# A change to a kernel

A Trainium2 kernel in raw Bass. Each change is traced through the code before it is run; then its result is given, and at the end why.

## The inputs

From the reference program:

~~~python
D_MODEL = 1024
BATCH = 1
SEQ = 256
DEPTH = 2
DEC_BATCH = 8
DEC_SEQ = 8
PAST_LEN = 1024
PAGE_SIZE = 128
H_A = 6
H_B = 6
H_C = 4
N_HEADS_TOT = H_A + H_B + H_C
D_HEAD = D_MODEL // N_HEADS_TOT
D_MIX = N_HEADS_TOT * D_HEAD
D_C = D_HEAD // 2
H_IDX = 8
D_IDX = D_HEAD
TOPK_MAX = 256
DIL_CFG = ((128, 1), (512, 4), (2048, 16))
A_WIN = 2048
N_BUCKETS = 32
MAX_DIST = 128
D_FF = 4 * D_MODEL
Q_BLOCK = 128
DN_ALPHA = (2 * DEPTH) ** 0.25
DN_BETA = (8 * DEPTH) ** -0.25
LN_EPS = 1e-5
PROJ_SIZES = (H_A * D_HEAD, H_A * D_HEAD, H_A * D_HEAD,
              H_B * D_HEAD, H_B * D_HEAD, H_B * D_HEAD,
              H_IDX * D_IDX, D_IDX, H_IDX,
              H_C * 2 * D_C, H_C * 2 * D_C, H_C * 2 * D_C)
N_IN = sum(PROJ_SIZES)
kernel_name = 'hybrid_dilated_dsa_diff_decoder'
~~~

The reference program's inputs, by name, type and shape:

~~~text
x_prompt: float32 [1, 256, 1024]
x_sample: float32 [8, 8, 1024]
cache_a_k: float32 [2, 8, 1024, 6, 64]
cache_a_v: float32 [2, 8, 1024, 6, 64]
cache_b_k: float32 [2, 80, 128, 6, 64]
cache_b_v: float32 [2, 80, 128, 6, 64]
cache_b_ik: float32 [2, 80, 128, 64]
cache_c_k: float32 [2, 80, 128, 4, 2, 32]
cache_c_v: float32 [2, 80, 128, 4, 64]
page_table: int32 [8, 8]
c_prompt: float32 [1, 1024]
c_sample: float32 [8, 1024]
rel_bias: float32 [32, 16]
w_ada_mix: float32 [2, 1024, 3072]
b_ada_mix: float32 [2, 3072]
w_in: float32 [2, 1024, 3656]
lam: float32 [2, 4, 32]
subln_g: float32 [2, 64]
w_o: float32 [2, 1024, 1024]
ln1_g: float32 [2, 1024]
ln1_b: float32 [2, 1024]
w_ada_mlp: float32 [2, 1024, 3072]
b_ada_mlp: float32 [2, 3072]
w_up: float32 [2, 1024, 4096]
w_down: float32 [2, 4096, 1024]
ln2_g: float32 [2, 1024]
ln2_b: float32 [2, 1024]
~~~

## The kernel

This version passes the check below. Parts that the changes do not touch are left out, as marked.

~~~python
import math
from contextlib import ExitStack
import numpy as np
import concourse.bass as bass
from concourse import mybir
F32 = mybir.dt.float32
BF16 = mybir.dt.bfloat16
I32 = mybir.dt.int32
ALU = mybir.AluOpType
ACT = mybir.ActivationFunctionType
AX_X = mybir.AxisListType.X
ds = bass.ds
P = 128
D = 1024
KD = D // P
DEPTH = 2
TP = 256
NB = 8
NT = 8
TS = NB * NT
T = TP + TS
# ... lines 22 to 33 left out
NCOND = 1 + NB
TOPK_P = min(256, TP // 4)
TOPK_S = min(256, L // 4)
ALPHA = (2 * DEPTH) ** 0.25
# ... lines 38 to 45 left out
ADA_T, V_T, FEAT_T, WO_T, UP_T, DOWN_T = 24, 8, 20, 8, 32, 32
# ... lines 47 to 91 left out
PARTS = {9: 4, 10: 5, 12: 6, 13: 7}
# ... lines 93 to 95 left out
MIXOUT = [some("wo", l, 0, WO_T) for l in range(DEPTH)]
MLP = [mlp_tiles(l) for l in range(DEPTH)]
STREAM = FIRST + [t for l in range(DEPTH) for t in (*(INDEX[l] if l == 0 else []), *PROJ[l], *RINGED[l], *MIXOUT[l], *GAP[l],
# ... lines 99 to 124 left out
class Signal:
    def __init__(self, sem, per, depth=0, each=1):
        self.sem, self.per, self.each, self.spare = sem, per, each, depth * each
    def done(self, l, n):
        return (l * self.per + n + 1) * self.each + self.spare
    def free(self, l, n):
        return (l * self.per + n + 1) * self.each
# ... lines 132 to 138 left out
def item(n):
    qt, g = n % 2, (6, 0, 1, 2, 7, 3, 4, 5)[n // 2]
    return qt, g, (P if qt == 0 else TP), (2 if g < 6 else 4)
def repeat(ap, n):
    return bass.AP(ap.tensor, ap.offset, [*[list(x) for x in ap.ap], [0, n]])
def program(nc, a, out):
    ctx = ExitStack()
    with ctx:
        def sb(name, shape, dt=F32):
            return ctx.enter_context(nc.sbuf_tensor(name, shape, dt))
        def sem(name):
            return ctx.enter_context(nc.semaphore(name))
        xT = sb("xT", [P, KD, T])
        hT = sb("hT", [P, KD, T])
# ... lines 153 to 156 left out
        pbias = sb("pbias", [P, H, TP])
        sbias = [sb(f"sbias{e}", [P, L]) for e in range(2)]
        ring = sb("ring", [P, RING, KD, P])
        wkibuf = sb("wki", [P, KD * (P + HI)])
        wki = wkibuf[:, :].rearrange("p (k m) -> p k m", k=KD)
        acc = wkibuf[:, 0:2 * T].rearrange("p (e t) -> p e t", e=2)
        big = sb("big", [P, 2 * SLOT])
        kv = big[:, :].rearrange("p (s w) -> p s w", s=2)
        k_in, v_in = ([kv[:, s, at:at + A_W].rearrange("p (j w) -> p j w", j=NPG) for s in range(2)] for at in (K_AT, V_AT_))
        ck_in, cv_in = ([kv[:, s, at:at + NPG * P].rearrange("p (j w) -> p j w", j=NPG) for s in range(2)]
                        for at in (CK_AT, CV_AT))
        uT = big[:, 0:FF // P * T].rearrange("p (m t) -> p m t", t=T)
        adarow = sb("adarow", [P, 512])
        PTi = adarow
        onehot = big[0:34, 0:NDIST]
        distb = big[:, 2048:2048 + NDIST]
        qs = sb("qs", [P, 2, P])
        qi = sb("qi", [P, PAIRS, 2, HI * NT])
        wall = sb("wall", [P, PAIRS, TS])
        rnew = sb("rnew", [P, PAIRS * NT])
        S = sb("S", [P, 2, L])
        znew = sb("znew", [P, 2 * (TS - NT) + NT])
        ptbuf = sb("ptbuf", [P, 9 * P])
        PT = ptbuf[:, :].rearrange("p (j r) -> p j r", j=9)
        osb = sb("osb", [P, P])
        workbuf = sb("workbuf", [P, 2 * WIDTH])
        work, scores = workbuf[:, 0:WIDTH], workbuf[:, WIDTH:2 * WIDTH]
        low, high = slice(0, TS), slice(TS, P)
        ahead = [x.rearrange("p (k m) -> p k m", k=KD)
                 for m in range(6) for x in (big[:, KD * P * (4 + m):KD * P * (5 + m)],
                                             zT[:, :, :].rearrange("p z t -> p (z t)")[:, KD * P * m:KD * P * (m + 1)])]
        spare = [big[:, FF // P * T + KD * P * m:FF // P * T + KD * P * (m + 1)].rearrange("p (k m) -> p k m", k=KD)
                 for m in range(4)]
        more = [[x[:, KD * P * m:KD * P * (m + 1)].rearrange("p (k m) -> p k m", k=KD) for m in range(4)]
                for x in (big[:, 6 * KD * P:], zT[:, :, :].rearrange("p z t -> p (z t)"))]
        index = [x.rearrange("p (k m) -> p k m", k=KD)
                 for whole in (oT[:, :, :].rearrange("p k t -> p (k t)"), vp[:, :, :].rearrange("p e d -> p (e d)"))
                 for x in (whole[:, 0:KD * P], whole[:, KD * P:2 * KD * P])]
# ... lines 195 to 200 stand in the diff
              for x in (*(big[:, FF // P * T + PAST * s:FF // P * T + PAST * s + PAST] for s in range(6)),
                        workbuf, ptbuf)]
        sel = sb("sel", [P, WIDTH], BF16)
        ranks = sb("ranks", [P, TOPK_S])
        bound = sb("bound", [P, 2])
        psc = sb("psc", [P, 384])
        psel = sb("psel", [P, 384], BF16)
        adaT = sb("adaT", [P, 2 * DEPTH, 24, NCOND])
        par_all = sb("par_all", [P, DEPTH, NPAR])
        gain = sb("gain", [P, KD, NCOND])
        shift = sb("shift", [P, KD, NCOND])
        sq = sb("sq", [P, 2, T])
        rstd = sb("rstd", [P, T])
        tmp = sq[:, 0, :]
        ident = sb("ident", [P, P])
        ident16 = sb("ident16", [P, P], BF16)
        onesd = sb("onesd", [P, P])
        oneshd = sb("oneshd", [P, P])
        zscale = sb("zscale", [P, NZ])
        cT = sb("cT", [P, KD, NCOND])
        sgm = sb("sgm", [P, KD, NCOND])
        cz = sb("cz", [P, KD, G])
        relb = sb("relb", [34, H])
        relrep = sb("relrep", [34, P])
        rep = sb("rep", [HI, 2 * HI * NT])
        tmask = sb("tmask", [2 * HI * NT, TS])
        selB = sb("selB", [P, NB, G], BF16)
        turnO = sb("turnO", [P, 4 * 2 * NT])
        ismap1 = sb("ismap1", [P, 2])
        epsc = sb("epsc", [P, 1])
        smask = sb("smask", [TS, NT])
        lamb = S[:, 0, 0:DEPTH * 4 * DC].rearrange("p (l a d) -> p l a d", l=DEPTH, a=4)
        lp = S[:, 1, 0:DEPTH * 2 * DC].rearrange("p (e d) -> p e d", d=DC)
        ls = sb("ls", [P, DEPTH * 2])
        cmask = sb("cmask", [P, TP])
        ptab = sb("ptab", [1, NB * NPG], I32)
# ... lines 237 to 243 left out
        psel_at = [TP, 0]
        dist_s = nc.dram_tensor("dist_sample", [REP * H, NDIST], F32, kind="Internal").ap()
        psf = ctx.enter_context(nc.psum_tensor("psf", [P, 8 * 512], F32))
        bank = [psf[:, 512 * i:512 * i + 512] for i in range(8)]
# ... lines 248 to 280 left out
        tile_used = sem("tile_used")
# ... lines 282 to 303 left out
        sel_set = Signal(sem("sel_set"), 1)
        q_set = Signal(sem("q_set"), UNITS)
        u_s = Signal(sem("u_s"), UNITS, 2, each=4)
        u_logit = Signal(sem("u_logit"), UNITS, 1)
        u_exp = Signal(sem("u_exp"), UNITS)
        u_tp = Signal(sem("u_tp"), UNITS, 1)
        u_tset = Signal(sem("u_tset"), UNITS, 1)
        u_nset = Signal(sem("u_nset"), UNITS)
        u_o = Signal(sem("u_o"), UNITS, 1, each=4)
        u_oset = Signal(sem("u_oset"), UNITS)
        u_ot = Signal(sem("u_ot"), UNITS)
        u_out = Signal(sem("u_out"), UNITS, 1)
        i_s = Signal(sem("i_s"), ITEMS, each=2)
        i_logit = Signal(sem("i_logit"), ITEMS, 1)
        i_exp = Signal(sem("i_exp"), ITEMS)
        i_p = Signal(sem("i_p"), ITEMS)
        i_tp = Signal(sem("i_tp"), ITEMS, 1)
        i_tset = Signal(sem("i_tset"), ITEMS)
        i_o = Signal(sem("i_o"), ITEMS, 1)
        i_out = Signal(sem("i_out"), ITEMS, 1)
        gn_sq = Signal(sem("gn_sq"), 2)
        gn_ps = Signal(sem("gn_ps"), 2)
        gn_std = Signal(sem("gn_std"), 2)
        gn_set = Signal(sem("gn_set"), 2)
        res_set = Signal(sem("res_set"), 2 * KD)
        ln_sq = Signal(sem("ln_sq"), 2 * KD)
        ln_acc = Signal(sem("ln_acc"), 2 * (KD - 1), 2)
        ln_m = Signal(sem("ln_m"), 2)
        ln_mm = Signal(sem("ln_mm"), 2)
        ln_msq = Signal(sem("ln_msq"), 2)
        ln_var = Signal(sem("ln_var"), 2)
        ln_std = Signal(sem("ln_std"), 2)
        ln_n = Signal(sem("ln_n"), 2 * KD)
        ln_x = Signal(sem("ln_x"), 2 * KD, 1)
        index_ps = sem("index_ps")
# ... lines 339 to 344 stand in the diff
        up_ps = Signal(sem("up_ps"), 4)
        up_relu = Signal(sem("up_relu"), FF // P, 2)
        up_set = Signal(sem("up_set"), FF // P, 2)
        block = ctx.enter_context(nc.Block())
        begin = [(ident[:], a["ident"]), (par_all[:, :, 0:P_NLAM], a["params"])]
        first = [(relb[0:32, :], a["rel_bias"]), (relb[32:34, :], a["relrows"]), (onehot, a["onehot"]),
                 (S[:, 0, 0:DEPTH * 4 * DC], a["lam"].to_broadcast([P, DEPTH * 4 * DC])),
                 (ismap1[:], a["ismap1"]), (zscale[:], a["zscale"])]
        consts = [(ident16[:], a["ident16"]), (onesd[:], a["onesd"]), (oneshd[:], a["oneshd"]),
                  (rep[:], a["rep"]), (tmask[:], a["tmask"]), (selB[0:TS], a["selB"]), (selB[TS:P], a["selB"]),
                  (turnO[3 * G:, 6 * NT:], a["sumC"][0:G, 0:2 * NT]), (cmask[:], a["cmask"]), (smask[:], a["smask"])]
        N_BEGIN = 16 * len(begin)
        N_FIRST = 16 * len(first)
        N_CONST = 16 * len(consts)
        N_DIST = 16 * (HA + HB + 2 * HC + P // REP)
        UNIT = [Unit(n) for n in range(UNITS)]
        def used(t):
            return PLACE[t] + 1
        DIST = ((0, 512), (512, 1024), (1024, NDIST))
        def dist_ps_at(c):
            u0, u1 = DIST[c]
            return bank[(0, 1, 3)[c]][:, 0:u1 - u0]
        def in_bank(m):
            return bank[(2, 5, 6, 7)[m]]
        def feat_bank(n):
            return bank[1 - n % 2]
        def late_bank(i):
            return bank[5 if i else 3]
        def gn_bank(c):
            return bank[(4, 2)[c]]
        def v_bank(g, tt):
            return (0, 1, 5, 6)[2 * g + tt]
        def up_bank(m):
            return bank[(5, 6, 0, 1)[m] if m < 4 else 6 + m % 2]
        def wo_bank(m):
            return bank[(5, 6, 0, 1)[m % 4]]
# ... lines 381 to 398 left out
        def _(sp):
            def load(t):
                kind, l, i = t
                r = ring_at(t)
                if r >= RING:
                    sp.wait_ge(tile_used, used(RINGS[r - RING]))
                k0 = 3 if kind == "wo" and i in parts else 0
# ... lines 406 to 421 left out
            def load_pages(l, at, pool, w0, dst, signal, which=range(NPG)):
                for j in which:
# ... lines 424 to 435 left out
            def load_c(l, u, at, half, which=range(NPG)):
                load_pages(l, at, a["pool_cv" if half else "pool_ck"], P * u.second, (ck_in, cv_in)[half][u.s],
                           (ld_ck, ld_cv)[half][u.s], which)
            row = NDIST
            def load_bias(n):
# ... lines 441 to 451 left out
                else:
                    p0 = n - HA - HB - 2 * HC
                    sp.dma_start(pbias[p0:P:P // REP],
                                 bass.AP(dist_s.tensor, DIST0 - P - p0, [[H * NDIST - P // REP, REP], [row, H], [1, TP]])
# ... lines 456 to 461 left out
            sp.dma_start(xT[:], a["x"]).then_inc(ld_x, 16)
# ... lines 463 to 466 left out
            for l in range(DEPTH):
# ... lines 468 to 522 left out
                for u in UNIT[:-2]:
                    if u.n == len(LATE) - 1:
                        sp.wait_ge(tile_used, used(MID[l][-1]))
                        for m in PARTS.values():
                            sp.dma_start(parts[m].rearrange("p k m -> p (k m)"),
# ... lines 528 to 541 left out
                for t in MIXOUT[l][:RING]:
# ... lines 543 to 553 left out
                for t in MIXOUT[l][RING:] + GAP[l]:
# ... lines 555 to 586 left out
            for k in range(1, KD, 2):
# ... lines 588 to 591 left out
                sp.dma_start(out["y"][:, k - 1:k + 1, :], xT[:, k - 1:k + 1, :]).then_inc(st_y, 16)
# ... lines 593 to 596 left out
        def _(pool):
# ... lines 598 to 605 left out
            def modulate_sample(scale, add, k):
                hs = hT[:, k, TP:T].rearrange("p (b t) -> p b t", t=NT)
                pool.tensor_tensor(hs, xT[:, k, TP:T].rearrange("p (b t) -> p b t", t=NT),
                                   repeat(scale[:, k, 1:NCOND], NT), ALU.mult)
                pool.drain()
                pool.tensor_tensor(hs, hs, repeat(add[:, k, 1:NCOND], NT), ALU.add).then_inc(h_sample.sem, 1)
            pool.wait_ge(ld_x, 16)
            for k in range(0, KD, 2):
                if k % 4 == 0:
                    pool.wait_ge(ada_set, 2 + k // 2)
                hs = hT[:, k:k + 2, TP:T].rearrange("p k (b t) -> p k b t", t=NT)
                pool.tensor_tensor(hs, xT[:, k:k + 2, TP:T].rearrange("p k (b t) -> p k b t", t=NT),
                                   repeat(adaT[:, 0, KD + k:KD + k + 2, 1:NCOND], NT), ALU.mult)
                pool.drain()
                pool.tensor_tensor(hs, hs, repeat(adaT[:, 0, k:k + 2, 1:NCOND], NT), ALU.add).then_inc(h_sample.sem, 2)
            for l in range(DEPTH):
# ... lines 622 to 627 left out
                for half in range(2):
                    q = slice(64 * half, 64 * half + 64)
                    for s in range(2):
                        tokens = zT[q, QI:QI + 4, TP:T].rearrange("p c (i s t) -> p s i c t", s=2, t=NT)
# ... lines 632 to 635 left out
                for u in UNIT:
                    pool.wait_ge(z_set.sem, z_set.done(l, MADE_AT[QB + 2 if u.second else QC]))
                    pool.wait_ge(u_s.sem, u_s.free(l, u.n))
                    t0 = TP + NT * u.b
# ... lines 640 to 654 left out
        def _(act):
# ... lines 656 to 661 left out
            act.activation(sgm[:], cT[:], ACT.Exp, scale=-1.0).then_inc(sig_exp, 1)
            def ada_out(t):
                n = ada_group(t)
                act.wait_ge(tile_used, used(t))
# ... lines 666 to 692 left out
            for l in range(DEPTH):
                if l:
                    act.wait_ge(st_state, 48 * l)
                def feature(m, ps):
# ... lines 697 to 700 left out
                    else:
                        act.wait_ge(tile_used, used(("feat", l, m)))
                    act.activation(zT[:, m, :], ps[:, 0:T], ACT.Copy, scale=zscale[:, m:m + 1]).then_inc(z_set.sem, 1)
# ... lines 704 to 713 left out
                act.activation(zT[0:HI, WI, :], bank[0][DH:KIWI, 0:T], ACT.Copy, scale=float(HI) ** -0.5
                               ).then_inc(z_set.sem, 1)
                def dots(n):
                    w = P if n < HI else TP
# ... lines 718 to 743 left out
                for t in PROJ[l]:
# ... lines 745 to 756 left out
                    if kind == "v" and i % 4 == 3:
                        g = i // 4
                        act.wait_ge(tile_used, used(t))
# ... lines 760 to 802 left out
                def place_outputs(u):
                    act.wait_ge(u_ot.sem, u_ot.done(l, u.n))
                    t0 = TP + NT * u.b
# ... lines 806 to 812 left out
                def root(c):
                    act.wait_ge(gn_ps.sem, gn_ps.done(l, c))
                    act.activation(sq[:, c, :], gn_bank(c)[:, 0:T], ACT.Sqrt, bias=epsc[:]).then_inc(gn_std.sem, 1)
# ... lines 816 to 836 left out
                    if NB <= u.n + 2 < UNITS:
                        act.wait_ge(u_o.sem, u_o.done(l, u.n))
                        load_c_values(UNIT[u.n + 2], was)
                    for k in slots[1:]:
                        exp_item(k)
                root(0)
                root(1)
                def squares(j, k):
                    act.wait_ge(res_set.sem, res_set.done(l, KD * j + k))
                    act.wait_ge(ln_acc.sem, ln_acc.free(l, (KD - 1) * j + k) if k < KD - 1
                                else ln_acc.done(l, (KD - 1) * j + k - 2))
                    act.activation(sq[:, k % 2, :], xT[:, k, :], ACT.Square).then_inc(ln_sq.sem, 1)
                def norm(j):
                    act.wait_ge(ln_m.sem, ln_m.done(l, j))
                    act.activation(rstd[:], mean_bank(j)[:, 0:T], ACT.Square).then_inc(ln_msq.sem, 1)
                    if j == 1 and l + 1 == DEPTH:
                        act.activation(hT[:, 0, :], mean_bank(j)[:, 0:T], ACT.Copy, scale=-1.0).then_inc(ln_mean, 1)
                    act.wait_ge(ln_var.sem, ln_var.done(l, j))
                    act.activation(rstd[:], rstd[:], ACT.Sqrt, bias=epsc[:]).then_inc(ln_std.sem, 1)
                    if j == 0 and GAP[l]:
                        ada_out(GAP[l][3])
                    if j == 1 and GAP2[l]:
                        ada_out(GAP2[l][3])
                    if j == 0 or l + 1 < DEPTH:
                        for k in range(KD):
                            act.wait_ge(ln_n.sem, ln_n.done(l, KD * j + k))
                            act.activation(hT[:, k, 0:TP], xT[:, k, 0:TP], ACT.Identity, scale=gain[:, k, 0:1],
                                           bias=shift[:, k, 0:1]).then_inc(h_prompt.sem, 1)
                        ada_out((MORE, MORE2)[j][l][3])
                    for k in range(KD if j == 0 or l + 1 < DEPTH else 6):
                        if j == 0 or l + 1 < DEPTH:
                            act.wait_ge(h_prompt.sem, h_prompt.done(l + j, KD * (1 - j) + k))
                            act.wait_ge(h_sample.sem, h_sample.done(l + j, KD * (1 - j) + k))
                        else:
                            act.wait_ge(ln_n.sem, ln_n.done(l, KD * j + k))
# ... lines 872 to 879 stand in the diff
                    if kind == "up":
                        if m < 4:
                            act.wait_ge(up_ps.sem, up_ps.done(l, m))
                        else:
                            act.wait_ge(tile_used, used(t))
                        act.wait_ge(up_set.sem, up_set.free(l, m))
                        act.activation(sq[:, m % 2, :], up_bank(m)[:, 0:T], ACT.Relu).then_inc(up_relu.sem, 1)
                    elif kind == "down":
                        if m % 4 == 3:
                            squares(1, m // 4)
                    elif m % 4 == 3:
                        ada_out(t)
                norm(1)
        @block.tensor
        def _(pe):
            for signal in (u_s, u_tp, u_o, i_tp, i_o, sc_ps):
                pe.sem_inc(signal.sem, signal.spare)
            def slot_of(t):
                r = ring_at(t)
                pe.wait_ge(ld_w[r % RING], 16 * (r // RING) + 16)
                return r % RING
            def wide(tile, kk):
                return tile.rearrange("p (e b) m -> p e (b m)", e=2)[:, kk, :]
            def h_wait(l, j, k):
                pe.wait_ge(h_prompt.sem, h_prompt.done(l, KD * j + k))
                pe.wait_ge(h_sample.sem, h_sample.done(l, KD * j + k))
            def chunk(t, ps, rhs):
                s = slot_of(t)
                for k in range(KD):
                    ins = pe.matmul(ps[:, 0:T], ring[:, s, k, :], rhs[:, k, :], start=k == 0, stop=k == KD - 1)
                ins.then_inc(tile_used, 1)
            def ada_tile(t):
                n, i = ada_group(t), t[2] % 4
                if i == 0 and n:
                    pe.wait_ge(ada_row, n)
# ... lines 915 to 928 left out
                ins.then_inc(tile_used, 1)
# ... lines 930 to 937 left out
            def sums(l, j):
                pe.wait_ge(ln_acc.sem, ln_acc.done(l, (KD - 1) * (j + 1) - 1))
                pe.matmul(mean_bank(j)[:, 0:T], onesd[:], acc[:, 0, :], start=True, stop=False)
                pe.matmul(square_bank(j)[:, 0:T], onesd[:], acc[:, 1, :], start=True, stop=False)
                pe.wait_ge(res_set.sem, res_set.done(l, KD * j + KD - 1))
                pe.matmul(mean_bank(j)[:, 0:T], onesd[:], xT[:, KD - 1, :], start=False, stop=True).then_inc(ln_m.sem, 1)
                pe.wait_ge(ln_sq.sem, ln_sq.done(l, KD * j + KD - 1))
                pe.matmul(square_bank(j)[:, 0:T], onesd[:], sq[:, (KD - 1) % 2, :], start=False, stop=True
                          ).then_inc(ln_mm.sem, 1)
            def part_of_queries(m, t, ks):
                s = slot_of(t)
                for k in ks:
                    if m == 0:
                        h_wait(0, 0, k)
                    ins = pe.matmul(in_bank(m)[:, 0:T], ring[:, s, k, :], hT[:, k, :], start=k == 0, stop=k == KD - 1)
# ... lines 953 to 966 left out
            for l in range(DEPTH):
                if l == 0:
                    for m, q in enumerate(INDEX[l]):
                        part_of_queries(m, q, range(KD // 2, KD)).then_inc(tile_used, 1)
# ... lines 971 to 973 left out
                else:
                    for m in range(4):
                        pe.wait_ge(ld_index[m], 16 * l)
                    for k in range(KD):
# ... lines 978 to 980 left out
                        for m in range(4):
                            ins = pe.matmul(in_bank(m)[:, 0:T], index[m][:, k, :], hT[:, k, :], start=k == 0, stop=k == KD - 1)
# ... lines 983 to 987 left out
                for k in range(KD):
                    ins = pe.matmul(bank[0][0:KIWI, 0:T], wki[:, k, DH:DH + KIWI], hT[:, k, :], start=k == 0, stop=k == KD - 1)
                ins.then_inc(z_ps.sem, 1)
                def prompt_dots(n):
                    qt, h = n // HI, n % HI
                    w = P if qt == 0 else TP
# ... lines 994 to 1016 left out
                def beside(n):
                    d = n - START[l]
                    if n == 0:
# ... lines 1020 to 1026 left out
                        pe.matmul(bank[7][:, 64:128], rep[:], zT[0:HI, WI, TP:T], start=True, stop=True
# ... lines 1028 to 1033 left out
                    if d == 0:
                        for i in range(PAIRS):
                            for s in range(2):
                                t0 = TP + NT * (2 * i + s)
# ... lines 1038 to 1057 left out
                def logits(u):
# ... lines 1059 to 1064 left out
                    t0 = TP + NT * u.b
# ... lines 1066 to 1123 left out
                def item_logits(n):
                    qt, g, w, maps = item(n)
                    pe.wait_ge(i_logit.sem, i_logit.free(l, n))
                    for i, at in enumerate(PARTS):
# ... lines 1128 to 1167 left out
                def mix_out(m, *ks):
                    s = slot_of(MIXOUT[l][m])
                    for k in ks:
                        ins = pe.matmul(wo_bank(m)[:, 0:T], ring[:, s, k, :], oT[:, AT_O[k], :],
                                        start=k == (3 if m in parts else 0), stop=k == KD - 1)
                    return ins
                def part_out(n):
                    pe.wait_ge(i_logit.sem, i_logit.done(l, SLOTS[n][0]))
                    pe.wait_ge(ld_parts, 16 * len(PARTS) * (l + 1))
                    for k in range(3):
                        ins = pe.matmul(bank[5][:, 0:T], parts[PARTS[n]][:, k, :], oT[:, AT_O[k], :], start=k == 0, stop=k == 2)
                    ins.then_inc(part_ps.sem, 1)
                def part_of_late(i, ks):
# ... lines 1181 to 1185 left out
                    for k in ks:
                        ins = pe.matmul(late_bank(i)[:, 0:T], tile[:, k, :], hT[:, k, :], start=k == 0, stop=k == KD - 1)
                    return ins
                def head_sums(c):
                    pe.wait_ge(gn_sq.sem, gn_sq.done(l, c))
                    pe.matmul(gn_bank(c)[:, 0:T], oneshd[:], sq[:, c, :], start=True, stop=True).then_inc(gn_ps.sem, 1)
                turned, made = turned if l else None, 0
                for t in PROJ[l]:
# ... lines 1194 to 1198 left out
                    if kind == "feat":
# ... lines 1200 to 1205 left out
                        chunk(t, feat_bank(made), hT)
                    else:
# ... lines 1208 to 1215 left out
                        for kk in range(2):
                            first, last = s + kk == 0, s == 3 and kk == 1
                            for h in range(2):
                                pe.matmul(bank[7][TS * h:TS * h + TS, 0:256], hT[:, 2 * s + kk, TP:T],
                                          wide(ring[:, slot], kk)[:, 256 * h:256 * h + 256], start=first, stop=last)
                        for kk in range(2):
                            first, last = s + kk == 0, s == 3 and kk == 1
                            for tt in range(2):
                                ins = pe.matmul(bank[v_bank(g, tt)], hT[:, 2 * s + kk, P * tt:P * tt + P],
                                                wide(ring[:, slot], kk), start=first, stop=last)
                        ins.then_inc(tile_used, 1)
# ... lines 1227 to 1233 left out
                chunk(MID[l][0], late_bank(0), hT)
                for u in UNIT[:-1]:
# ... lines 1236 to 1248 left out
                    if u.n in PARTS:
                        part_out(u.n)
                    if u.n + 1 < len(LATE):
# ... lines 1252 to 1255 left out
                        part_of_late(i, range(KD // 2, KD)).then_inc(late_ps.sem if i in HOMED else tile_used, 1)
# ... lines 1257 to 1284 left out
                for m in range(4):
                    mix_out(m, 6, 7).then_inc(tile_used, 1)
                for m in range(4, KD):
                    pe.wait_ge(res_set.sem, res_set.done(l, m - 4))
                    mix_out(m, *range(3 if m in parts else 0, KD)).then_inc(tile_used, 1)
# ... lines 1290 to 1296 left out
                for k in range(KD):
# ... lines 1298 to 1300 left out
                    for m in range(4):
                        ins = pe.matmul(up_bank(m)[:, 0:T], spare[m][:, k, :], hT[:, k, :], start=k == 0, stop=k == KD - 1)
                        if k == KD - 1:
                            ins.then_inc(up_ps.sem, 1)
                for t in MLP[l][4:]:
                    kind, _, i = t
                    if kind == "up":
                        pe.wait_ge(up_relu.sem, up_relu.free(l, i))
                        chunk(t, up_bank(i), hT)
                    elif kind == "down":
# ... lines 1311 to 1313 left out
                        if q == 0 and m >= 2:
                            pe.wait_ge(res_set.sem, res_set.done(l, KD + m - 2))
# ... lines 1316 to 1319 left out
                        ins.then_inc(tile_used, 1)
# ... lines 1321 to 1335 left out
            for k in range(2, KD):
                pe.matmul(less_bank(k)[:, 0:T], ident[:], xT[:, k, :], start=True, stop=False)
                pe.matmul(less_bank(k)[:, 0:T], ident[:], hT[:, 0, :], start=False, stop=True).then_inc(ln_less, 1)
        @block.vector
        def _(dve):
            for signal in (pd_acc, u_logit, u_out, i_logit, i_out, up_set, ln_acc):
                dve.sem_inc(signal.sem, signal.spare)
            dve.wait_ge(sig_exp, 1)
            dve.tensor_scalar(sgm[:], sgm[:], 1.0, None, ALU.add)
# ... lines 1345 to 1348 left out
            dve.tensor_tensor(cz[:, :, 0:NCOND], cT[:], sgm[:], ALU.mult).then_inc(silu_done, 1)
            dve.wait_ge(ld_begin, N_BEGIN)
            def ada_add(t):
# ... lines 1352 to 1354 left out
                to = adaT[:, 2 * l + j, 4 * q:4 * q + 4, :]
                groups = bank[4].rearrange("p (c g n) -> p c n g", c=4, g=4)[:, :, 0:NCOND, :]
                b0 = P_ADA + 24 * j + 4 * q
                dve.tensor_reduce(to, groups, AX_X, ALU.add)
                dve.drain()
                bias = repeat(par_all[:, l, b0:b0 + 4], NCOND)
                if q < 2:
                    ins = dve.tensor_tensor(to, to, bias, ALU.add)
                else:
                    ins = dve.scalar_tensor_tensor(to, to, 1.0, bias, ALU.add, ALU.add)
                ins.then_inc(ada_set, 1)
            def first_h(*ks):
                for k in ks:
                    dve.tensor_scalar(hT[:, k, 0:TP], xT[:, k, 0:TP], adaT[:, 0, KD + k, 0:1], adaT[:, 0, k, 0:1],
                                      ALU.mult, ALU.add).then_inc(h_prompt.sem, 1)
# ... lines 1370 to 1372 left out
            dve.wait_ge(ld_x, 16)
            first_h(0, 1, 2, 3)
            ada_add(FIRST[11])
            ada_add(FIRST[15])
            dve.drain()
            first_h(4, 5, 6, 7)
            dve.wait_ge(ld_first, N_FIRST)
            dve.tensor_copy(relrep[:].rearrange("k (r h) -> k r h", h=H),
                            bass.AP(relb[:].tensor, relb[:].offset, [list(relb[:].ap[0]), [0, P // H], [1, H]])
                            ).then_inc(rel_again, 1)
            dve.tensor_tensor(lp.rearrange("p (l e) d -> p l e d", e=2), lamb[:, :, 0::2, :], lamb[:, :, 1::2, :],
                              ALU.mult)
            dve.drain()
            dve.tensor_reduce(ls[:], lp, AX_X, ALU.add).then_inc(lam_sum, 1)
            for c, (u0, u1) in enumerate(DIST):
                dve.wait_ge(dist_ps, c + 1)
                dve.tensor_copy(distb[:, u0:u1], dist_ps_at(c)).then_inc(dist_sb, 1)
            dve.wait_ge(lam_exp, 1)
            for l in range(DEPTH):
                nlam = par_all[:, l, P_NLAM:P_NLAM + 1]
                dve.tensor_tensor(nlam, ls[:, 2 * l + 1:2 * l + 2], ls[:, 2 * l:2 * l + 1], ALU.subtract)
                dve.drain()
                dve.tensor_scalar(nlam, nlam, -LAM_INIT[l], None, ALU.add)
                sub = par_all[:, l, P_SUB:P_SUB + 1]
                dve.tensor_scalar(sub, sub, 1.0 - LAM_INIT[l], None, ALU.mult)
                dve.drain()
                dve.scalar_tensor_tensor(par_all[:, l, P_COEF:P_COEF + 1], nlam, ismap1[:, 0:1], ismap1[:, 1:2],
                                         ALU.mult, ALU.add)
                dve.drain()
                dve.memset(par_all[0:3 * G, l, P_COEF:P_COEF + 1], 1.0)
            dve.wait_ge(zeroed, 2)
            heads = ident[:, 0:3 * G].rearrange("p (c r) -> p c r", r=G)[:, :, 0:2 * NT]
            dve.tensor_copy(turnO[:, 0:6 * NT].rearrange("p (c r) -> p c r", r=2 * NT), heads)
            def gated(l, j, m, ps):
                g = adaT[:, 2 * l + j, 2 * KD + m, :]
                dve.tensor_scalar(rstd[:, 0:TP], ps[:, 0:TP], g[:, 0:1], None, ALU.mult)
# ... lines 1409 to 1414 stand in the diff
                dve.drain()
                if j == 0 and m in parts:
                    dve.tensor_tensor(x, x, rstd[:], ALU.add).then_inc(res_set.sem, 1)
                else:
                    dve.scalar_tensor_tensor(x, x, ALPHA, rstd[:], ALU.mult, ALU.add).then_inc(res_set.sem, 1)
# ... lines 1420 to 1432 stand in the diff
                dve.tensor_tensor(gain[:], ada[:, KD:2 * KD, :], repeat(par_all[:, l, at:at + KD], NCOND), ALU.mult)
                dve.tensor_tensor(shift[:], ada[:, KD:2 * KD, :], repeat(par_all[:, l, at + KD:at + 2 * KD], NCOND),
                                  ALU.mult)
                dve.drain()
                dve.tensor_tensor(shift[:], shift[:], ada[:, 0:KD, :], ALU.add)
                dve.drain()
            def norm(l, j):
                def less_mean(*ks):
                    for k in ks:
                        dve.tensor_tensor(xT[:, k, :], xT[:, k, :], mean_bank(j)[:, 0:T], ALU.subtract)
                last = j == 1 and l + 1 == DEPTH
                def scaled(*ks):
                    for k in ks:
                        dve.tensor_tensor(xT[:, k, :], xT[:, k, :], rstd[:], ALU.mult).then_inc(ln_n.sem, 1)
                def sample_first():
                    hs = hT[:, 0, TP:T].rearrange("p (b t) -> p b t", t=NT)
                    dve.drain()
                    dve.tensor_tensor(hs, xT[:, 0, TP:T].rearrange("p (b t) -> p b t", t=NT),
                                      repeat(gain[:, 0, 1:NCOND], NT), ALU.mult)
                    dve.drain()
                    dve.tensor_tensor(hs, hs, repeat(shift[:, 0, 1:NCOND], NT), ALU.add).then_inc(h_sample.sem, 1)
                dve.wait_ge(ln_mm.sem, ln_mm.done(l, j))
                dve.wait_ge(ln_msq.sem, ln_msq.done(l, j))
                dve.tensor_tensor(rstd[:], square_bank(j)[:, 0:T], rstd[:], ALU.subtract).then_inc(ln_var.sem, 1)
                if last:
                    dve.wait_ge(ln_mean, 1)
                    for k in range(2):
                        dve.tensor_tensor(xT[:, k, :], xT[:, k, :], hT[:, 0, :], ALU.add)
                else:
                    less_mean(0, 1)
                dve.wait_ge(ln_std.sem, ln_std.done(l, j))
                dve.reciprocal(rstd[:], rstd[:])
                dve.drain()
                scaled(0)
                if last:
                    scaled(1)
                    for k in range(2, KD):
                        dve.wait_ge(ln_less, k - 1)
                        dve.tensor_tensor(xT[:, k, :], less_bank(k)[:, 0:T], rstd[:], ALU.mult).then_inc(ln_n.sem, 1)
                    dve.drain()
                    for k in range(6, KD):
                        g = P_LN + 2 * KD * j + k
                        dve.tensor_scalar(xT[:, k, :], xT[:, k, :], par_all[:, l, g:g + 1], par_all[:, l, g + KD:g + KD + 1],
                                          ALU.mult, ALU.add).then_inc(ln_y, 1)
# ... lines 1477 to 1493 left out
            def rank():
# ... lines 1495 to 1502 left out
                dve.tensor_scalar(other, holds, 0.5, -TAKEN, ALU.is_lt, ALU.mult)
                dve.drain()
                dve.tensor_tensor_reduce(out=other, in0=other, in1=ranks[:], scale=1.0, scalar=-TAKEN, op0=ALU.add,
                                         op1=ALU.min, accum_out=bound[:, 0:1])
                dve.drain()
                dve.scalar_tensor_tensor(holds, ranks[:], bound[:, 0:1], holds, ALU.is_equal, ALU.mult)
                dve.drain()
                dve.tensor_reduce(bound[:, 1:2], holds, AX_X, ALU.add)
# ... lines 1511 to 1513 left out
            def select_count():
                dve.tensor_tensor_scan(work, sel[:], sel[:], 0.0, ALU.add, ALU.max)
                dve.drain()
            def select():
                dve.scalar_tensor_tensor(work, work, bound[:, 1:2], sel[:], ALU.is_le, ALU.mult)
                dve.drain()
                dve.scalar_tensor_tensor(work, scores, bound[:, 0:1], work, ALU.is_gt, ALU.add)
                dve.drain()
                dve.tensor_scalar(sel[:], work, 0.5, FAR, ALU.is_lt, ALU.mult).then_inc(sel_set.sem, 1)
            for l in range(DEPTH):
# ... lines 1524 to 1527 left out
                for e in range(2):
# ... lines 1529 to 1531 left out
                    ins = dve.tensor_tensor(
                        bass.AP(first.tensor, first.offset, [list(first.ap[0]), [TS + 2 * NT, PAIRS], [1, NT]]),
                        own(bank[7][q, 64:128]), own(tmask[q, :]), ALU.mult)
                ins.then_inc(wi_set.sem, 1)
                dve.drain()
                def weigh(n):
                    qt, h = n // HI, n % HI
                    w, at = (P, psel_at[0]) if qt == 0 else (TP, psel_at[1])
                    dve.wait_ge(pd_relu.sem, pd_relu.done(l, n))
                    dve.scalar_tensor_tensor(psc[:, at:at + w], S[:, n % 4 // 2, 256 * (n % 2):256 * (n % 2) + w],
                                             wiq[:, qt, h:h + 1],
                                             cmask[:, TP - w:TP] if h == 0 else psc[:, at:at + w], ALU.mult, ALU.add
                                             ).then_inc(pd_acc.sem, 1)
                    dve.drain()
                blocks = [(psel_at[0], P), (psel_at[1], TP)]
# ... lines 1547 to 1553 left out
                def read_logits(u):
# ... lines 1555 to 1557 left out
                    dve.tensor_tensor_reduce(out=S[:, 0, :], in0=psf[:, 0:L], in1=sbias[u.second][:], scale=1.0,
                                             scalar=-3e38, op0=ALU.add, op1=ALU.max, accum_out=mx[:, u.s, 0:1])
                    dve.drain()
                    dve.tensor_scalar(nmx[:, u.s, 0:1], mx[:, u.s, 0:1], -1.0, None, ALU.mult).then_inc(u_logit.sem, 1)
                turned, made, taken = MORE2[l - 1][3] if l else None, 0, 0
                for t in PROJ[l]:
# ... lines 1564 to 1567 left out
                    if made == START[l] + PAIRS:
# ... lines 1569 to 1571 left out
                        dve.tensor_tensor(work[high, HALF:WIDTH], bank[7][0:TS, 256:256 + NT], smask[:], ALU.add
# ... lines 1573 to 1588 left out
                def read_outputs(u):
                    dve.wait_ge(u_o.sem, u_o.done(l, u.n))
                    dve.tensor_tensor(rs[:, u.s, 0:1], sm[:, u.s, 0:1], sm[:, u.s, 1:2], ALU.add)
# ... lines 1592 to 1594 left out
                    dve.tensor_scalar(osb[:], bank[3][:, 0:P], rs[:, u.s, 0:1], par_all[:, l, P_COEF:P_COEF + 1],
                                      ALU.mult, ALU.mult).then_inc(u_oset.sem, 1)
                def place_outputs(u):
                    dve.wait_ge(u_ot.sem, u_ot.done(l, u.n))
                    t0 = TP + NT * u.b
# ... lines 1600 to 1605 left out
                def item_read(n):
# ... lines 1607 to 1610 left out
                    for m in range(maps):
                        head = 2 * g + m if g < 6 else HA + HB + 2 * (g - 6) + m // 2
                        dve.tensor_tensor_reduce(out=S[:, 1, w * m:w * m + w],
                                                 in0=bank[5 + m % 2][:, w * (m // 2):w * (m // 2) + w],
                                                 in1=pbias[:, head, TP - w:TP], scale=1.0, scalar=-3e38, op0=ALU.add,
                                                 op1=ALU.max, accum_out=mxi[:, m:m + 1])
                    dve.drain()
                    dve.tensor_scalar(nmxi[:, 0:maps], mxi[:, 0:maps], -1.0, None, ALU.mult).then_inc(i_logit.sem, 1)
                def item_scale(n):
# ... lines 1620 to 1624 left out
                    for m in range(0, maps, 1 if g < 6 else 2):
                        ins = dve.tensor_scalar(of(m), of(m), rsi[:, m:m + 1], None, ALU.mult)
                    if g >= 6:
                        dve.tensor_scalar(rsi[:, 1:maps:2], rsi[:, 1:maps:2], par_all[:, l, P_NLAM:P_NLAM + 1], None, ALU.mult)
                        dve.drain()
                        for m in range(0, maps, 2):
                            ins = dve.scalar_tensor_tensor(of(m), of(m + 1), rsi[:, m + 1:m + 2], of(m), ALU.mult, ALU.add)
# ... lines 1632 to 1639 left out
                def head_squares(c):
                    o = oT[:, 3 + 4 * c, :]
                    dve.tensor_tensor(sq[:, c, :], o, o, ALU.mult).then_inc(gn_sq.sem, 1)
                def head_norm(c):
                    o = oT[:, 3 + 4 * c, :]
                    dve.wait_ge(gn_std.sem, gn_std.done(l, c))
                    dve.reciprocal(sq[:, c, :], sq[:, c, :])
                    dve.drain()
                    dve.scalar_tensor_tensor(o, o, par_all[:, l, P_SUB:P_SUB + 1], sq[:, c, :], ALU.mult, ALU.mult
# ... lines 1649 to 1661 left out
                def part_residual(i, m):
                    x = xT[:, m, :]
# ... lines 1664 to 1668 left out
                    dve.scalar_tensor_tensor(x, x, ALPHA, rstd[:], ALU.mult, ALU.add)
                early = taken
                for u in UNIT[:-1]:
# ... lines 1672 to 1681 left out
                    if n + 1 >= len(LATE):
                        item_out(slots[0] - 1)
                        item_scale(slots[0])
                        if n in PARTS:
                            part_residual(list(PARTS).index(n), PARTS[n])
                        place_outputs(u)
                    else:
                        item_scale(slots[0])
                        if n not in PLACED_BY_ACT:
                            item_out(slots[0] - 1)
                            if n == NB - 2:
                                select_count()
                            place_outputs(u)
                    for k in slots[1:]:
                        turned_item(k - 1)
                        item_read(k)
                        item_scale(k)
                        item_out(k - 1)
                    upto = min(TOPK_S // 8, early + 3 * (n + 1))
                    while taken < upto:
                        take8(taken)
                        taken += 1
                    if n == NB - 3:
                        rank()
                    if n == NB - 2:
                        select()
                    for _ in range(TAKES.get(n, 0)):
                        prompt_take8()
                    if n == max(TAKES):
                        dve.tensor_scalar(psel[:], psc[:], TAKEN / 2, FAR, ALU.is_gt, ALU.mult).then_inc(psel_set.sem, 1)
                turned_unit(UNIT[-1])
                turned_item(ITEMS - 1)
                dve.drain()
                head_squares(0)
                read_outputs(UNIT[-1])
                item_out(ITEMS - 1)
                place_outputs(UNIT[-1])
                dve.drain()
                head_squares(1)
                gains(l, 0)
                head_norm(0)
                head_norm(1)
                if l:
# ... lines 1725 to 1731 stand in the diff
                turned = None
                for t in MLP[l]:
                    kind, _, i = t
                    if kind == "up":
                        dve.wait_ge(up_relu.sem, up_relu.done(l, i))
                        dve.tensor_tensor(uT[:, i, :], sq[:, i % 2, :], sq[:, i % 2, :], ALU.mult).then_inc(up_set.sem, 1)
                        if i == 4:
                            turned = MORE[l][3]
                    elif kind == "down":
                        if i == 3:
                            dve.wait_ge(ln_x.sem, ln_x.done(l, KD - 1))
                        if i == 4 * KD - 1 and l + 1 < DEPTH:
                            dve.drain()
                            gains(l, 1)
                        if i % 4 == 3:
                            dve.wait_ge(tile_used, used(t))
                            residual(l, 1, i // 4)
                    else:
                        turned = t if i % 4 == 3 else turned
                        continue
                    if turned is not None:
                        ada_add(turned)
                        turned = None
                if turned is not None:
                    ada_add(turned)
                norm(l, 1)
                if GAP2[l]:
                    ada_add(GAP2[l][3])
def bucket(dist):
    exact, n_buckets, far = 16, 32, 128
    n = max(dist, 0)
    if n < exact:
        return n
    return min(exact + int(math.log(n / exact) / math.log(far / exact) * (n_buckets - exact)), n_buckets - 1)
def constants():
# ... lines 1767 to 1791 left out
    p, j = np.arange(P)[:, None], np.arange(TP)[None]
# ... lines 1793 to 1803 left out
def kernel(**inputs):
# ... lines 1805 to 1834 left out
    xs = np.concatenate([v["x_prompt"].reshape(TP, D), v["x_sample"].reshape(TS, D)])
    cond = np.concatenate([v["c_prompt"], v["c_sample"]])
    arrays = {
        "x": xs.reshape(T, KD, P).transpose(2, 1, 0), "cond": cond.reshape(NCOND, KD, P).transpose(2, 1, 0),
# ... lines 1839 to 1861 left out
    vpr = got["vp"].transpose(0, 2, 1, 3).reshape(DEPTH, TP, D)
# ... lines 1863 to 1866 left out
    pr = lambda x, *s: np.ascontiguousarray(x).reshape(DEPTH, 1, TP, *s)
    sm = lambda x, *s: np.ascontiguousarray(x).reshape(DEPTH, NB, NT, *s)
    p, s = slice(0, TP), slice(TP, T)
    new_k = np.concatenate([c_k.reshape(DEPTH, NB, PAST, HA, DH), sm(ka[:, s], HA, DH)], 2)
    new_v = np.concatenate([c_v.reshape(DEPTH, NB, PAST, HA, DH), sm(vsm[..., VA:VB], HA, DH)], 2)
    return (y[p].reshape(1, TP, D).copy(), y[s].reshape(NB, NT, D).copy(),
# ... lines 1873 to 1876 left out
~~~

## The check

Each version is built for the chip and then run in the instruction-level simulator with its race detector on. The run must end, and the outputs must be finite and agree with the reference within bounds. A version can fail by a data race, a semaphore race, a deadlock, NaN or inf, wrong values, a read of memory that it has not written, or a refusal by the build. The simulator fills memory that was never written with NaN and refuses most reads of bytes that still belong to an earlier tile.

## Change 1, to the kernel above

~~~diff
--- before.py
+++ after.py
@@ -195,6 +195,8 @@
         late_home = {i: x.rearrange("p (k m) -> p k m", k=KD) for i, x in zip(HOMED, (
             wkibuf[:, 0:KD * P], zT[:, QI:QI + 4, :].rearrange("p z t -> p (z t)")[:, 0:KD * P],
             oT[:, 4:8, :].rearrange("p k t -> p (k t)")[:, 0:KD * P]))}
+        gates = [hT[:, :, :].rearrange("p k t -> p (k t)")[:, 3 * P * len(PARTS) + T * i:3 * P * len(PARTS) + T * i + T]
+                 for i in range(2)]
         parts = {m: hT[:, :, :].rearrange("p k t -> p (k t)")[:, 3 * P * i:3 * P * i + 3 * P].rearrange("p (k m) -> p k m", k=3)
                  for i, m in enumerate(PARTS.values())}
         ik = [x[:, 0:PAST].rearrange("p (j w) -> p j w", j=NPG)
@@ -339,6 +341,7 @@
         late_ps = Signal(sem("late_ps"), len(HOMED))
         part_ps = Signal(sem("part_ps"), len(PARTS))
         part_set = Signal(sem("part_set"), len(PARTS))
+        wo_gate = Signal(sem("wo_gate"), KD - 1)
         ln_mean = sem("ln_mean")
         ln_less = sem("ln_less")
         ln_y = sem("ln_y")
@@ -872,8 +875,17 @@
                         g = P_LN + 2 * KD * j + k
                         act.activation(xT[:, k, :], xT[:, k, :], ACT.Identity, scale=par_all[:, l, g:g + 1],
                                        bias=par_all[:, l, g + KD:g + KD + 1]).then_inc(ln_x.sem, 1)
+                def gate_prompt(m):
+                    act.wait_ge(tile_used, used(MIXOUT[l][m]))
+                    if m > 1:
+                        act.wait_ge(res_set.sem, res_set.done(l, m - 2))
+                    act.activation(gates[m % 2][:, 0:TP], wo_bank(m)[:, 0:TP], ACT.Identity,
+                                   scale=adaT[:, 2 * l, 2 * KD + m, 0:1]).then_inc(wo_gate.sem, 1)
+                gate_prompt(0)
                 for k in range(KD):
                     squares(0, k)
+                    if k + 1 < KD - 1:
+                        gate_prompt(k + 1)
                 norm(0)
                 for t in MLP[l]:
                     kind, _, m = t
@@ -1409,6 +1421,31 @@
                 ins = dve.tensor_tensor(rstd[:, TP:T].rearrange("p (b t) -> p b t", t=NT),
                                         ps[:, TP:T].rearrange("p (b t) -> p b t", t=NT), repeat(g[:, 1:NCOND], NT), ALU.mult)
                 return ins
+            def add_sums(l, j, m, which):
+                x = xT[:, m, :]
+                if which == 0:
+                    if m:
+                        dve.tensor_tensor(acc[:, 0, :], x if m > 1 else xT[:, 0, :], acc[:, 0, :] if m > 1 else x, ALU.add)
+                    return
+                dve.wait_ge(ln_sq.sem, ln_sq.done(l, KD * j + m))
+                if m == 0:
+                    dve.tensor_copy(acc[:, 1, :], sq[:, 0, :]).then_inc(ln_acc.sem, 1)
+                else:
+                    dve.tensor_tensor(acc[:, 1, :], acc[:, 1, :], sq[:, m % 2, :], ALU.add).then_inc(ln_acc.sem, 1)
+            def residual_gated(l, m):
+                g, gate, x = adaT[:, 2 * l, 2 * KD + m, :], gates[m % 2], xT[:, m, :]
+                dve.wait_ge(wo_gate.sem, wo_gate.done(l, m))
+                dve.tensor_tensor(gate[:, TP:T].rearrange("p (b t) -> p b t", t=NT),
+                                  wo_bank(m)[:, TP:T].rearrange("p (b t) -> p b t", t=NT), repeat(g[:, 1:NCOND], NT), ALU.mult)
+                dve.drain()
+                if m in parts:
+                    dve.tensor_tensor(x, x, gate, ALU.add).then_inc(res_set.sem, 1)
+                else:
+                    dve.scalar_tensor_tensor(x, x, ALPHA, gate, ALU.mult, ALU.add).then_inc(res_set.sem, 1)
+                dve.drain()
+                add_sums(l, 0, m, 0)
+                if m:
+                    add_sums(l, 0, m - 1, 1)
             def residual(l, j, m):
                 ps, x = (wo_bank(m) if j == 0 else bank[6 + m % 2]), xT[:, m, :]
                 gated(l, j, m, ps)
@@ -1420,13 +1457,8 @@
                 if m + 1 == KD:
                     return
                 dve.drain()
-                if m:
-                    dve.tensor_tensor(acc[:, 0, :], x if m > 1 else xT[:, 0, :], acc[:, 0, :] if m > 1 else x, ALU.add)
-                dve.wait_ge(ln_sq.sem, ln_sq.done(l, KD * j + m))
-                if m == 0:
-                    dve.tensor_copy(acc[:, 1, :], sq[:, 0, :]).then_inc(ln_acc.sem, 1)
-                else:
-                    dve.tensor_tensor(acc[:, 1, :], acc[:, 1, :], sq[:, m % 2, :], ALU.add).then_inc(ln_acc.sem, 1)
+                add_sums(l, j, m, 0)
+                add_sums(l, j, m, 1)
             def gains(l, j):
                 at = P_LN + 2 * KD * j
                 ada = adaT[:, 2 * l + 1, :, :] if j == 0 else adaT[:, 2 * l + 2, :, :]
@@ -1725,7 +1757,12 @@
                     dve.wait_ge(ln_x.sem, ln_x.done(l - 1, 2 * KD - 1))
                 for m in range(KD):
                     dve.wait_ge(tile_used, used(MIXOUT[l][m]))
-                    residual(l, 0, m)
+                    if m < KD - 1:
+                        residual_gated(l, m)
+                    else:
+                        dve.drain()
+                        add_sums(l, 0, m - 1, 1)
+                        residual(l, 0, m)
                 norm(l, 0)
                 if GAP[l]:
                     ada_add(GAP[l][3])
~~~

### Trace

1. Hunks in order.
- `gates`: two views of `hT`, flattened columns 1536+320i to 1856+320i.
- `wo_gate`: new Signal, per = 7.
- ACT: `gate_prompt(m)` for m = 0..6, interleaved with `squares(0, k)`. It reads `wo_bank(m)` and `adaT`, and writes `gates[m % 2][:, 0:256]`.
- DVE helpers: `add_sums` (acc halves 0 and 1) and `residual_gated` (gate columns 256:320, `xT`, `res_set`, acc).
- `residual` now calls `add_sums` twice.
- The DVE wo loop uses `residual_gated` for m = 0..6. For m = 7 it runs a drain, the late sum for m = 6, then the old `residual`.

2. Bounds of the new views. T = 256 + 64 = 320, so `hT` holds 8·320 = 2560 columns per partition. `parts` has four tiles of 384, columns 0..1535. The gates take 1536..1855 and 1856..2175. They are in bounds and disjoint from `parts` and from each other, so a DMA into `parts` or a `part_out` matmul never touches them.

3. Is `hT` still live when ACT writes gate 0? Its readers are PE matmuls: features, v and the late MID tiles. ACT first runs `act.wait_ge(tile_used, used(MIXOUT[l][m]))`, and that increment sits on a matmul issued after them. The Trainium skill's TensorE page states that MATMULs start and complete in program order, so these reads are over. Earlier ACT and Pool writes of `hT` were waited for by PE through `h_wait`.

4. Who next overwrites columns 1536..2175? ACT's `norm(0)` writes `hT[:, k, 0:TP]` after `ln_n.done(l, k)`. DVE increments that after `ln_mm` and `ln_std`, which depend on `res_set` for m = 7, long after the last gate read. DVE's `sample_first` touches only k = 0. The wait before Pool's norm call of `modulate_sample` is left out; the printed body multiplies `xT` after normalization. Nothing printed lets it run early.

5. Gate slot reuse. Gate 2 goes into slot 0 after ACT waits `res_set.done(l, 0)`. DVE attaches that increment to the very instruction that reads gate 0, so the read has completed. Gate 3 waits for res 1, gate 6 for res 4. DVE's own write to columns 256:320 in trip m follows its read in trip m-2 with several `dve.drain()` calls between. The first use of each slot is fully covered: ACT fills 0:256, DVE fills 256:320, and a wait on `wo_gate` plus a drain precede the read of all 320.

6. `wo_gate` values. Layer 0 waits 1..7 and receives 7 increments. Layer 1 waits 8..14. Only ACT increments, in order, once per m, and m = 7 uses neither. The count matches `KD - 1`.

7. Deadlock run, first trips. ACT does gate 0, then squares 0 waits on res 0. DVE takes wo_gate 1, gives res 0, skips `acc[:, 0, :]` at m = 0, and goes to m = 1, waiting for wo_gate 2. ACT does squares 0, then gate 1. DVE gives res 1, writes acc 0 as x0 + x1, waits ln_sq for 0, copies acc 1 and gives ln_acc its first increment. ACT meanwhile does squares 1 (ln_acc threshold 2, supplied by the spare 2), then gate 2, which needs res 0.

8. Middle and last trips. Squares k needs ln_acc at k + 1, meaning k - 1 real increments. DVE's trip k-1 supplies the sum of m = k-2, which is increment number k-1. For k = 6, threshold 7 means 5 increments, reached in trip 5. Trip 6 adds m = 5. At m = 7, `add_sums(l, 0, 6, 1)` waits ln_sq for 6; ACT's squares 6 needs res 6 and 5 increments, both present. Then ACT's squares 7 waits `ln_acc.done(l, 5)` = 8, six real increments, already given, and res 7, which comes from `residual`. No cycle.

9. Does the one-trip delay let `sq` be overwritten early? Squares k writes slot k % 2, last read by the sum of m = k-2. The threshold in step 8 covers exactly that sum, including k = 7 (sum of m = 5).

10. PE side. `mix_out(m)` for m = 4..7 waits res m-4. Both readers of that bank have finished: ACT's read precedes `wo_gate`, and DVE waits on `wo_gate`, reads columns 256:320, drains, then gives `res_set`. So no write meets a read. Could ACT and DVE read one bank together? DVE reads `wo_bank(m)` only after ACT's read m completed. ACT's gate m+1 is in another of banks 5, 6, 0, 1. Gate m+4 cannot overtake because of its res m+2 wait. At m = 7 ACT does no gate read.

11. `sums`: PE waits for the seventh ln_acc increment. It now comes at the start of the m = 7 trip, after acc half 0 for m = 6 was written. The mean and square banks are in omitted lines, but all seven gated bank reads precede that increment, as the old reads did. Only the read for m = 7 follows it, also as before. The circular question whether `residual` for m = 7 needs `sums` closes in the negative: its trip waits only `tile_used` and, in the late sum ahead of it, ln_sq for 6.

12. Is `adaT[:, 2l, 16+m, 0:1]` visible to ACT for gate 0, which waits only `tile_used`? Just before, `root(1)` waited `gn_ps`, from PE's `head_sums(1)`, from DVE's `head_squares(1)`, which follows a `dve.drain()`. The printed DVE lines from there to the wo loop contain no `ada_add`, so the DVE additions the old `residual` relied on precede it.

13. DVE read-after-write. `acc[:, 0, :]` and `acc[:, 1, :]` are each read in the next trip after drains. The m = 7 trip opens with its own drain before updating acc 1. `x` is drained before the sum reads it. Afterwards, `gated` for m = 7 writes `rstd`, untouched by gates; ACT rewrites it only after `ln_m`, which follows res 7.

14. Arithmetic and legality. Prompt columns use gate index 0, sample columns use 1..8, as in `gated`. Tiles 4..7 are in `parts` and use plain add, the ALPHA multiply having been done in `part_residual`. The ACT scale is a [P, 1] fp32 pointer and the PSUM read is fp32. The DVE product has one PSUM input. All are legal.

15. Weighing. No fault follows from the printed lines. The riskiest access is ACT's write into `gates[m % 2]` inside `hT`; it is closed by `act.wait_ge(res_set.sem, res_set.done(l, m - 2))` and, for the first use, by the `tile_used` wait. The forecast is that this version passes; the remaining doubt lies in omitted lines.

Verdict before the run: it passes the check (chance of passing: 90 in 100).

### Result

The version passed the check. It also gave the right result on a Trainium2 chip.

## Why change 1 passed

A near version failed with a data race:

~~~text
PsumBankConflict: PSUM bank conflict (core 0): Activation READ(psf) and the earlier DVE READ(psf) both use PSUM bank 5, partitions 0-31, and nothing orders them: the earlier instruction is DVE instruction #535 and engine Activation is only synchronized with DVE instructions through #534.
Prior Instruction I-15052 : DVE TensorTensor wait:S[tile_used]>=66 out=[dt.float32@hT_set+1792:[[2560, 128], [1, 64]]] in=[dt.float32@psf_set+2816:[[4096, 128], [1, 64]], dt.float32@adaT_set+145:[[864, 128], [1, 8], [0, 8]]] op=AluOpType.mult 
[cut]
~~~

From that version to this one:

~~~diff
--- before.py
+++ after.py
@@ -1435,8 +1435,8 @@
             def residual_gated(l, m):
                 g, gate, x = adaT[:, 2 * l, 2 * KD + m, :], gates[m % 2], xT[:, m, :]
+                dve.wait_ge(wo_gate.sem, wo_gate.done(l, m))
                 dve.tensor_tensor(gate[:, TP:T].rearrange("p (b t) -> p b t", t=NT),
                                   wo_bank(m)[:, TP:T].rearrange("p (b t) -> p b t", t=NT), repeat(g[:, 1:NCOND], NT), ALU.mult)
                 dve.drain()
-                dve.wait_ge(wo_gate.sem, wo_gate.done(l, m))
                 if m in parts:
                     dve.tensor_tensor(x, x, gate, ALU.add).then_inc(res_set.sem, 1)
@@ -1761,4 +1761,5 @@
                         residual_gated(l, m)
                     else:
+                        dve.drain()
                         add_sums(l, 0, m - 1, 1)
                         residual(l, 0, m)
~~~

The riskiest place is PSUM bank 5, 6, 0 or 1 while ACT and DVE both read `wo_bank(m)`: ACT takes the 256 prompt columns, DVE the 64 sample columns. Both follow `tile_used`, and that alone does not order one against the other.

In `residual_gated` the line `dve.wait_ge(wo_gate.sem, wo_gate.done(l, m))` stands before the DVE multiply. The increment sits on ACT's own activation, so ACT's read has finished. ACT's next gate is in another bank, and gate m+4 waits for res m+2.

The near version had that wait after the multiply and its drain. Its message names the DVE TensorTensor: output at hT 1792 = 1536 + 256, input at psf 2816 = 5·512 + 256, adaT 145 = 16·9 + 1. That is m = 0, layer 0, waiting only on `tile_used>=66`. The second party is an Activation read of bank 5, likely `gate_prompt(0)`, which waits only on `tile_used`. The columns are disjoint, but the rule goes by bank and quadrant. The Trainium skill's PSUM page says two engines on one bank × quadrant collide, reads against reads included. The message applies the same rule. The other added line, `dve.drain()` at m = 7, orders only DVE's own update of `acc[:, 1, :]` and has no part in this message.

In the passing version, slot reuse in `gates` is closed by `res_set.done(l, m - 2)`, and 7 `wo_gate` increments per layer meet waits 1..7 and 8..14.

The trace in hindsight. The forecast was right. Step 10 decided it: it asked whether ACT and DVE could read one bank together and closed it with the wait on `wo_gate` ahead of the DVE read. That is the line the near version had moved. Steps 5, 6 and 8 hold on a recount of slots, semaphore values and `ln_acc` thresholds. Steps 3, 4 and 11 lean on left-out lines: the late matmuls' place in the PE queue, Pool's wait before the next modulation, and the mean and square banks. The pass, in the simulator and on the chip, fits all three but does not show which lines secure them.

To carry over. When an elementwise PSUM read is split between ACT and DVE, check that one engine waits for the other's read of the same bank and quadrant before its own read starts, even where the columns are disjoint.
